# A change to a kernel

A Trainium2 kernel in raw Bass. Each change is traced through the code before it is run; then its result is given, and at the end why.

## The inputs

From the reference program:

~~~python
D_MODEL = 1024
BATCH = 1
SEQ = 512
DEPTH = 1
N_META = 16
BLOCK = 128
PAD = BLOCK - N_META
HEAD_DIM = 64
N_HEADS_A = 8
N_KV_A = 2
GROUP_A = N_HEADS_A // N_KV_A
WINDOW = 128
N_HEADS_B = 8
T5_BUCKETS = 32
T5_MAX_DIST = 128
PEER_HEADS = 8
PEER_NKEYS = 128
PEER_EXPERTS = PEER_NKEYS * PEER_NKEYS
PEER_DQ = 256
PEER_TOPK = 16
PEER_CHUNK = 128
LN_EPS = 1e-5
NEG = -1e30
DEEPNORM_ALPHA = (2 * DEPTH) ** 0.25
DEEPNORM_BETA = (8 * DEPTH) ** -0.25
FORGET_BIAS = 3.0
W_QA = N_HEADS_A * HEAD_DIM
W_KA = N_KV_A * HEAD_DIM
W_B = N_HEADS_B * HEAD_DIM
IN_SIZES = (W_QA, W_KA, W_KA, W_B, W_B, W_B, N_HEADS_B, D_MODEL, D_MODEL)
IN_VALUE_COLS = (False, False, True, False, False, True, False, False, False)
IN_COLS = W_QA + 2 * W_KA + 3 * W_B + N_HEADS_B + 2 * D_MODEL
kernel_name = 'hybrid_swa_fox_peer_block'
_drawn_inputs = setup_inputs
def setup_inputs(seed: int = 0) -> dict:
    key = jax.random.key(seed)
    ks = jax.random.split(key, 24)
    f32 = jnp.float32
    D = D_MODEL
    beta = DEEPNORM_BETA
    nrm = lambda k, shape, s: jax.random.normal(k, shape, f32) * s
    x = nrm(ks[0], (BATCH, SEQ, D), 1.0)
    meta_tokens = nrm(ks[1], (N_META, D), 1.0)
    emb_ln_g = 1.0 + nrm(ks[2], (D,), 0.02)
    emb_ln_b = nrm(ks[3], (D,), 0.02)
    rel_bias = nrm(ks[4], (T5_BUCKETS, N_HEADS_A), 0.5)
    in_keys = jax.random.split(ks[5], len(IN_SIZES))
    w_in = jnp.concatenate(
        [nrm(kk, (DEPTH, D, n), D ** -0.5 * (beta if isv else 1.0))
         for kk, n, isv in zip(in_keys, IN_SIZES, IN_VALUE_COLS)], axis=-1)
    b_in = nrm(ks[6], (DEPTH, IN_COLS), 0.02)
    f0 = W_QA + 2 * W_KA + 3 * W_B
    b_in = b_in.at[:, f0:f0 + N_HEADS_B].add(FORGET_BIAS)
    attn_sinks = nrm(ks[7], (DEPTH, N_HEADS_A), 0.5)
    w_pa = nrm(ks[8], (DEPTH, W_QA, D), W_QA ** -0.5 * beta)
    w_pb = nrm(ks[9], (DEPTH, W_B, D), W_B ** -0.5 * beta)
    w_o = nrm(ks[10], (DEPTH, D, D), D ** -0.5 * beta)
    ln1_g = 1.0 + nrm(ks[11], (DEPTH, D), 0.02)
    ln1_b = nrm(ks[12], (DEPTH, D), 0.02)
    peer_wq = nrm(ks[13], (DEPTH, D, PEER_HEADS * PEER_DQ), D ** -0.5)
    peer_subkeys = nrm(ks[14], (DEPTH, PEER_HEADS, 2, PEER_NKEYS, PEER_DQ // 2), (PEER_DQ // 2) ** -0.5)
    peer_u = nrm(ks[15], (DEPTH, PEER_EXPERTS, D), D ** -0.5 * beta)
    peer_v = nrm(ks[16], (DEPTH, PEER_EXPERTS, D), beta)
    ln2_g = 1.0 + nrm(ks[17], (DEPTH, D), 0.02)
    ln2_b = nrm(ks[18], (DEPTH, D), 0.02)
    return {'x': x, 'meta_tokens': meta_tokens, 'emb_ln_g': emb_ln_g, 'emb_ln_b': emb_ln_b,
            'rel_bias': rel_bias, 'w_in': w_in, 'b_in': b_in, 'attn_sinks': attn_sinks,
            'w_pa': w_pa, 'w_pb': w_pb, 'w_o': w_o, 'ln1_g': ln1_g, 'ln1_b': ln1_b,
            'peer_wq': peer_wq, 'peer_subkeys': peer_subkeys, 'peer_u': peer_u, 'peer_v': peer_v,
            'ln2_g': ln2_g, 'ln2_b': ln2_b}
def setup_inputs(seed=0):
    import zlib
    import numpy as np
    out = dict(_drawn_inputs(seed))
    spreads = {}
    factors = {'meta_tokens': 21.143,
     'rel_bias': 3.852,
     'attn_sinks': 64.0,
     'ln2_g': 8.243,
     'ln2_b': 8.334}
    for name, (base, spread) in spreads.items():
        noise = np.random.default_rng([zlib.crc32(name.encode()), seed]).standard_normal(out[name].shape)
        drawn = base * np.exp(spread * noise) if base else spread * noise
        out[name] = __import__('jax').numpy.asarray(drawn.astype(out[name].dtype))
    for name, factor in factors.items():
        out[name] = (out[name] * factor).astype(out[name].dtype)
    return out
~~~

## The kernel

This version passes the check below. Parts that the changes do not touch are left out, as marked.

~~~python
from contextlib import ExitStack
import numpy as np
import concourse.bass as bass
from concourse import mybir
P = 128
D = 1024
SEQ = 512
META = 16
COLS = SEQ + META
HALF = COLS // 2
KT = D // P
NBLK = SEQ // P
HEADS = 8
HD = 64
NKEYS = 128
TOPK = 16
BUCKETS = 32
EPS = 1e-5
ALPHA = 2.0 ** 0.25
NEG = -1e30
LOWEST = -3.0e38
GATE_SCALE = 2.0 ** 15
RING = 4
N_PROJ = 19
N_MERGE = 24
N_OUT = 8
N_PQ = 16
FIRST_MERGE = N_PROJ
N_GATE = 2 * (KT - 1)
FIRST_MIX = FIRST_MERGE + N_GATE
FIRST_OUT = FIRST_MERGE + N_MERGE
FIRST_PQ = FIRST_OUT + N_OUT
FIRST_U = FIRST_PQ + N_PQ
FIRST_V = FIRST_U + NKEYS
UNITS = 2 * NBLK * HEADS
EXTRA = 16
PARTS = P // EXTRA
DENSE = SEQ - P - EXTRA
LAST = FIRST_V + NKEYS
PADDED = 64
CHUNK = 8
BATCHES = DENSE // CHUNK
STORED = 16
STORES = DENSE // STORED
VGROUP = 8
GATHERS = 7
SLOTS = HEADS * TOPK
MORE = SLOTS // PARTS
COLUMNS = SLOTS + MORE
NEAR, FAR_COLS = 4, 4
CANDS = NEAR * TOPK + (TOPK - NEAR) * FAR_COLS
DECODE = [4, 16, 48, 84]
TURN = [None, 21, 57, 93]
BATCH_AT = [23 + 2 * b for b in range(16)] + [59 + 2 * b for b in range(16)] + [95 + b for b in range(14)]
LOW_BY_ACT = 32
SEARCHES = sorted([(FIRST_PQ + 4 + 2 * h, FIRST_PQ + 5 + 2 * h, 0, h) for h in range(HEADS)] +
# ... lines 57 to 59 left out
UNIT_FIRST = [first for first, _, _, _ in SEARCHES]
UNIT_SECOND = [second for _, second, _, _ in SEARCHES]
DOT, AXPY = 0, 1
HALF_SLOTS = SLOTS // 2
ITEMS = ([(DOT, j) for j in range(HALF_SLOTS)] +
# ... lines 65 to 69 left out
DOTS_DONE = [max(i + 1 for i, it in enumerate(ITEMS) if it == (DOT, j)) for j in range(COLUMNS)]
COEF = 16
# ... lines 72 to 78 left out
    for at in DECODE:
# ... lines 80 to 82 left out
    for at in BATCH_AT:
# ... lines 84 to 87 left out
    for at in TURN[1:]:
# ... lines 89 to 102 left out
AHEAD = 3
ITEMS_AT = [0]
# ... lines 105 to 110 left out
ALU = mybir.AluOpType
ACT = mybir.ActivationFunctionType
AX = mybir.AxisListType
C_ID, C_MASK, C_IOTA, C_IOTA16, C_EPS, C_ONE, C_SUM = 0, 128, 256, 384, 400, 401, 402
C_COLS = 402 + EXTRA
class Chain:
    def __init__(self, eng, sem):
        self.eng, self.sem, self.n, self.past = eng, sem, 0, 0
    def mark(self, ins):
        ins.then_inc(self.sem, 1)
        self.n += 1
    def settle(self):
        self.eng.wait_ge(self.sem, self.n + self.past)
    def settle_apart(self, memset, spare):
        self.settle()
        memset(spare, 0.0)
    def link(self, ins):
        self.mark(ins)
        self.settle()
    def loop(self, i, each):
        self.start, self.each, self.past = self.n, each, i * each
    def end(self, times):
        assert self.n - self.start == self.each, (self.n - self.start, self.each)
        self.n = self.start + self.each * times
        self.past = 0
def unit_of(u):
    window = u < UNITS // 2
    n, h = (u % (UNITS // 2)) // HEADS, u % HEADS
    tile, half = (h % 4, h // 4) if window else (h // 2, h % 2)
    return window, n, h, tile, half
def pieces_of(u):
    window, n, _, _, _ = unit_of(u)
    if window:
        return [(0, META, None), (META, P, 0)] if n == 0 else [(0, P, n - 1), (P, P, n)]
    return [(0, META, None)] + [(META + P * b, P, b) for b in range(n + 1)]
def width_of(u):
    c, k, _ = pieces_of(u)[-1]
    return c + k
PAIRED = UNITS // 2
STEPS = [(u, u + 1) for u in range(0, PAIRED, 2)] + [(u,) for u in range(PAIRED, UNITS)]
N_STEPS = len(STEPS)
def placed(s):
    return [(u, i * width_of(u)) for i, u in enumerate(STEPS[s])]
def pieces_at(s):
    return [(u, first + c, keys, b) for u, first in placed(s) for c, keys, b in pieces_of(u)]
def has_meta(s):
    return sum(b is None for _, _, _, b in pieces_at(s))
TILES = [4] * 16 + [2] * 16 + [3, 3, 2, 2, 2, 2, 2, 0] + [0] * 8
def tiles_before(s):
    return sum(TILES[:s])
def slab_ended(s):
    done, before = tiles_before(s + 1) // KT, tiles_before(s) // KT
    return done - 1 if 0 <= s < N_STEPS and done > before else None
def block_ended(s):
    return STEPS[s][-1] // HEADS if 0 <= s < N_STEPS and STEPS[s][-1] % HEADS == HEADS - 1 else None
def build(nc, x, meta, consts, buckets, outside, norm_cols, b_cols, rel_bias, sinks, w_proj, w_merge, w_out,
          w_pq, subkeys, u_exp, v_exp, u_rows, norm_rows, out):
    ctx = ExitStack()
    with ctx:
        def sem(name):
            return ctx.enter_context(nc.semaphore(name))
        def place(stack, **specs):
            return [stack.enter_context(nc.sbuf_tensor(n, s, t)) for n, (s, t) in specs.items()]
# ... lines 174 to 178 left out
        ident = cst[:, C_ID:C_ID + P]
# ... lines 180 to 189 left out
        acc, = place(ctx, acc=([P, KT, SEQ], F32))
# ... lines 191 to 194 left out
            vT, logf = place(s, vT=([P, 5, COLS], F32), logf=([HEADS, 6, COLS], F32))
        with ExitStack() as s:
            oT_hi, oT_lo = place(s, oT_hi=([P, 2, 4, SEQ], F32R), oT_lo=([P, 2, 4, SEQ], F32R))
            with ExitStack() as t:
                kaT, qbT, kbT = place(t, kaT=([P, COLS], F32), qbT=([P, 4, SEQ], F32), kbT=([P, 4, COLS], F32))
                vN, vM = place(t, vN=([P, NBLK, 640], F32), vM=([META, 640], F32))
                ckB, cq = place(t, ckB=([P, HEADS, COLS], F32), cq=([P, NBLK, HEADS], F32))
                pexp, pT, pM = place(t, pexp=([P, 2, COLS], F32), pT=([P, 2, SEQ], F32), pM=([META, 2, 2, P], F32))
                nmax, rsum, sexp, snk = place(t, nmax=([P, UNITS], F32), rsum=([P, 2, UNITS], F32),
                                              sexp=([P, UNITS], F32), snk=([P, 2, HEADS], F32))
                with ExitStack() as v:
                    relb, buck, wrow = place(v, relb=([BUCKETS, HEADS], F32), buck=([BUCKETS, 3 * P], F32),
                                             wrow=([HEADS, 2, 3 * P], F32))
                early_gates, = place(t, early_gates=([P, N_GATE // 2, SEQ], F32))
            gate, mix = place(s, gate=([P, 2, 2, SEQ], F32), mix=([P, 2, 2, SEQ], F32))
            m_hi, m_lo = place(s, m_hi=([P, KT, SEQ], F32R), m_lo=([P, KT, SEQ], F32R))
        with ExitStack() as s:
            diag, unit_h = place(s, diag=([P, 2 * NBLK, P], F32), unit_h=([P, 2, SEQ], F32))
            stats1, mv1, rs1 = place(s, stats1=([P, NBLK, 12], F32), mv1=([P, NBLK, 2], F32), rs1=([P, 5, NBLK], F32))
        with ExitStack() as s:
            h_row, y_row = place(s, h_row=([P, D], F32), y_row=([P, D], F32))
            y_more, = place(s, y_more=([P, D], F32))
            dots, coef, idx, g_row = place(s, dots=([P, COLUMNS], F32), coef=([P, COLUMNS], F32),
                                           idx=([P, COLUMNS], U32), g_row=([P, COLUMNS], F32))
            idx_last, = place(s, idx_last=([P, SLOTS], U32))
            keys, best, gsum = place(s, keys=([P, 2, SLOTS], F32), best=([P, 2, SLOTS], F32), gsum=([P, 3, HEADS], F32))
            iabT, gT_hi, gT_lo, iota_h = place(s, iabT=([P, P // CHUNK, 2, CHUNK], F16), gT_hi=([P, P], F16),
                                                   gT_lo=([P, P], F32), iota_h=([P, NKEYS, 2], F16))
            stats2, mv2, rs2 = place(s, stats2=([P, NBLK, 12], F32), mv2=([P, NBLK, 2], F32), rs2=([P, 5, NBLK], F32))
            with ExitStack() as t:
                now, rest, cand, topv = place(t, now=([P, 2, 2, NKEYS], F32), rest=([P, 2 * NKEYS], F32),
                                              cand=([P, CANDS], F32), topv=([P, 2, TOPK], F32))
                topi, flat, pos = place(t, topi=([P, 2, 2, SLOTS], U32), flat=([P, 2, SLOTS], U32), pos=([P, 4, SLOTS], U32))
                posh, far, toph, iota_t = place(t, posh=([P, 4, SLOTS], F16), far=([P, SLOTS], F16), toph=([P, 2, SLOTS, 2], F16),
                                           iota_t=([P, TOPK, TOPK], F16))
            with ExitStack() as t:
                gel_in, = place(t, gel_in=([P, RING, DENSE], F32))
# ... lines 232 to 241 left out
                    hotG_hi=([P, 2, CHUNK // 2, NKEYS, 2], F16), hotG_lo=([P, 2, CHUNK // 2, NKEYS, 2], F16))
                gates, = place(t, gates=([P, 2, NKEYS, STORED], F32))
            with ExitStack() as t:
                act_t, act_hi, act_lo = place(t, act_t=([P, RING, DENSE], F32), act_hi=([P, RING, DENSE], F32R),
                                              act_lo=([P, RING, DENSE], F32R))
                gate_even, _, gate_odd = place(t, gate_even=([P, STORES, VGROUP * STORED], F32),
                                               gate_pad=([P, PADDED], F32),
                                               gate_odd=([P, STORES, VGROUP * STORED], F32))
                gate_in = (gate_even, gate_odd)
        h_more = acc[:, :, 0:P]
        eq = y_more[:, :].bitcast(F16).rearrange("p (h j i) -> p h j i", h=HEADS, i=TOPK)
        psS = ctx.enter_context(nc.psum_tensor("psS", [P, 2, 2 * SEQ], F32))
        psT = ctx.enter_context(nc.psum_tensor("psT", [P, 2 * SEQ], F32))
        psO = ctx.enter_context(nc.psum_tensor("psO", [P, 2, SEQ], F32))
        banks = [psS[:, 0, 0:SEQ], psS[:, 0, SEQ:], psS[:, 1, 0:SEQ], psS[:, 1, SEQ:],
                 psT[:, 0:SEQ], psT[:, SEQ:], psO[:, 0, :], psO[:, 1, :]]
        def out_bank(m):
            return (m + 4) % KT
        wide = [psS[:, 0, :], psS[:, 1, :], psT[:, :], psO[:, :, :].rearrange("p o q -> p (o q)")]
        w_dram = nc.dram_tensor("w_dram", [P, HEADS, 3 * P], F32).ap()
        c_dram = nc.dram_tensor("c_dram", [HEADS, COLS], F32).ap()
        sc_dram = nc.dram_tensor("sc_dram", [NBLK, P, 2 * HEADS * NKEYS], F32).ap()
        gelu_dram = nc.dram_tensor("gelu_dram", [NKEYS, P, DENSE], F32).ap()
        gates_dram = nc.dram_tensor("gates_dram", [NKEYS // VGROUP, P, STORES, VGROUP * STORED], F32).ap()
        idx_dram = nc.dram_tensor("idx_dram", [EXTRA, SLOTS], U32).ap()
        g_dram = nc.dram_tensor("g_dram", [EXTRA, SLOTS], F32).ap()
        v_rows = v_exp.rearrange("b a d -> (b a) d")
        cst_in, bias_in, x_in, keys_in = sem("cst_in"), sem("bias_in"), [sem(f"x_in{t}") for t in range(5)], sem("keys_in")
        landed = [sem(f"landed{r}") for r in range(RING)]
        hi_done, lo_done, slab_used = sem("hi_done"), sem("lo_done"), sem("slab_used")
        std_done, norm_done, turned, xT_done, hT_hi_done, hT_lo_done = (
            sem("std_done"), sem("norm_done"), sem("turned"), sem("xT_done"), sem("hT_hi_done"), sem("hT_lo_done"))
        evacuated = sem("evacuated")
        z_done, soft_done, c_done, c_out, ck_in, c_turned = (
            sem("z_done"), sem("soft_done"), sem("c_done"), sem("c_out"), sem("ck_in"), sem("c_turned"))
        w_mm, w_done, w_stored, biasA_in = sem("w_mm"), sem("w_done"), sem("w_stored"), sem("biasA_in")
        v_turned, v_ready = sem("v_turned"), sem("v_ready")
# ... lines 279 to 282 left out
        gate_done, mix_done, m_hi_done, m_lo_done = sem("gate_done"), sem("mix_done"), sem("m_hi_done"), sem("m_lo_done")
        r_done, h_done = sem("r_done"), sem("h_done")
        r_turned, r_stats_done, var1_done, std1_done = sem("r_turned"), sem("r_stats_done"), sem("var1_done"), sem("std1_done")
# ... lines 286 to 307 left out
        act_step, dve_step = sem("act_step"), sem("dve_step")
        block = ctx.enter_context(nc.Block())
        def staging(q):
            return (q + STORES) % 2
        stores_of = [sum(staging(q) == r for q in range(STORES)) for r in range(2)]
        def slab_source(n):
            if n < FIRST_MERGE:
                return w_proj[n]
            if n < FIRST_OUT:
                return w_merge[n - FIRST_MERGE]
            if n < FIRST_PQ:
                return w_out[n - FIRST_OUT]
            if n < FIRST_U:
                return w_pq[n - FIRST_PQ]
            if n < FIRST_V:
                return u_exp[n - FIRST_U]
            return v_exp[n - FIRST_V]
        def load(sp, n):
            if n >= RING:
                sp.wait_ge(lo_done, n - RING + 1)
            sp.dma_start(raw[:, n % RING, :], slab_source(n)).then_inc(landed[n % RING], 16)
        def split_hi(act, n):
            act.wait_ge(landed[n % RING], 16 * (n // RING + 1))
            if n >= RING:
                act.wait_ge(slab_used, n - RING + 1)
            nc.scalar.activation(hi[:, n % RING, :], raw[:, n % RING, :], ACT.Copy).then_inc(hi_done, 1)
        def split_lo(dve, n):
            dve.wait_ge(hi_done, n + 1)
            nc.vector.tensor_tensor(lo[:, n % RING, :], raw[:, n % RING, :], hi[:, n % RING, :].bitcast(F32),
                                    ALU.subtract).then_inc(lo_done, 1)
        def pq_bank(q):
            return banks[(0, 2, 6, 7)[q]] if q < 4 else banks[2 * (q % 2)]
        def split_product(out_ap, w_h, w_l, x_h, x_l, start, stop):
            nc.tensor.matmul(out_ap, w_h, x_l, start=start, stop=False)
            nc.tensor.matmul(out_ap, w_l, x_h, start=False, stop=False)
            return nc.tensor.matmul(out_ap, w_h, x_h, start=False, stop=stop)
        def slab_parts(slot, k):
            return hi[:, slot, k * P:(k + 1) * P], lo[:, slot, k * P:(k + 1) * P]
        def gate_input(v):
            half = N_GATE // 2
            return early_gates[:, v, :] if v < half else late_gates[:, v - half, :]
        def exp_count(s):
            return sum(2 if unit_of(u)[0] else 1 for step in STEPS[:s + 1] for u in step)
        def meta_count(s):
            return sum(has_meta(t) > 0 for t in range(s + 1))
        @block.sync
        def _(sp):
# ... lines 355 to 366 left out
            for n in range(RING, LAST):
# ... lines 368 to 392 left out
                if v == 20:
                    sp.wait_ge(slab_used, FIRST_V)
                    sp.dma_start(gain_shift[:, :, :].rearrange("p r d -> p (r d)"),
                                 norm_rows.rearrange("r d -> (r d)").partition_broadcast(P)).then_inc(rows_in, 16)
# ... lines 397 to 431 left out
        def _(act):
# ... lines 433 to 452 left out
            for b in range(NBLK + 1):
                act.wait_ge(v_turned, b + 1)
                if b < NBLK:
                    nc.scalar.activation(vN[:, b, :], psS[:, b % 2, 0:640], ACT.Copy).then_inc(v_ready, 1)
                else:
                    nc.scalar.activation(vM[:, :], psT[0:META, 0:640], ACT.Copy).then_inc(v_ready, 1)
            for s in range(N_STEPS + 4):
# ... lines 460 to 472 left out
                if v is not None:
                    act.wait_ge(slab_used, FIRST_MERGE + v + 1)
                    tile = N_PROJ + 8 * (v % 2) + v // 2
                    nc.scalar.activation(gate_input(v), psS[:, v % 2, SEQ:], ACT.Identity,
# ... lines 477 to 496 left out
            for m in range(KT):
# ... lines 498 to 503 left out
                else:
                    for j in range(3):
                        n = FIRST_MIX + m + j
                        split_hi(act, n + AHEAD)
                        if j < 2:
                            act.wait_ge(slab_used, n + 1)
                            nc.scalar.activation(gate[:, m % 2, j, :], psS[:, m % 2, j * SEQ:(j + 1) * SEQ], ACT.Sigmoid,
                                                 bias=bcol[:, N_PROJ + 8 * j + m:N_PROJ + 8 * j + m + 1]).then_inc(gate_done, 1)
                act.wait_ge(mix_done, m + 1)
                nc.scalar.activation(m_hi[:, m, :], mix[:, m % 2, 0, :], ACT.Copy).then_inc(m_hi_done, 1)
            for m in range(N_OUT):
                split_hi(act, FIRST_OUT + m + AHEAD)
            act.wait_ge(var1_done, 1)
            nc.scalar.activation(rs1[:, 0, :], mv1[:, :, 1], ACT.Sqrt, bias=eps).then_inc(std1_done, 1)
            act.wait_ge(rs1_done, 1)
            for t in range(NBLK):
                nc.scalar.activation(diag[:, NBLK + t, :], ident, ACT.Copy, scale=rs1[:, 4, t:t + 1]).then_inc(shift_done, 1)
            for k in range(KT):
                act.wait_ge(unit_done, k + 1)
# ... lines 523 to 529 left out
            for q in range(N_PQ + 1):
                if q < N_PQ:
                    n = FIRST_PQ + q
                    split_hi(act, n + AHEAD)
                    act.wait_ge(slab_used, n + 1)
                    if q >= 2:
                        act.wait_ge(sc_mm, q - 1)
                    nc.scalar.activation(pq_hi[:, q % 2, :], pq_bank(q), ACT.Copy).then_inc(pq_hi_done, 1)
                if q >= 1:
                    act.wait_ge(sc_mm, q)
                    if q >= 3:
                        act.wait_ge(sc_out[(q - 1) % 2], 16 * ((q - 1) // 2))
                    nc.scalar.activation(sc[:, (q - 1) % 2, :], banks[4 + (q - 1) % 4], ACT.Copy).then_inc(sc_done, 1)
            def gate_exp(t):
                act.wait_ge(less_done, t + 1)
                nc.scalar.activation(best[:, t % 2, :], best[:, t % 2, :], ACT.Exp).then_inc(g_exp_done, 1)
            def rows_of_first_block():
                act.wait_ge(row_turned, 1)
                nc.scalar.activation(h_row[:, :], wide[2], ACT.Copy)
                nc.scalar.activation(h_more, wide[3].rearrange("p (k d) -> p k d", k=KT), ACT.Copy)
                nc.scalar.activation(y_row[:, :], wide[2], ACT.Copy, scale=ALPHA).then_inc(row_done, 1)
            def evacuate_batch(b):
                act.wait_ge(G_mm, b + 1)
                chunk, part = b // (STORED // CHUNK), b % (STORED // CHUNK)
                if part == 0 and chunk >= 2:
                    act.wait_ge(first_out[staging(chunk)], 16 * (chunk // 2))
                    act.wait_ge(gates_out[staging(chunk)], 16 * (chunk // 2))
                nc.scalar.activation(gates[:, staging(chunk), :, part * CHUNK:(part + 1) * CHUNK],
                                     wide[2 + b % 2].rearrange("p (c b) -> p b c", c=CHUNK), ACT.Copy,
                                     scale=1.0 / GATE_SCALE).then_inc(G_act, 1)
            def store_chunk(q):
                act.wait_ge(G_act, (q + 1) * (STORED // CHUNK))
                r = staging(q)
                for groups, sent in ((slice(0, 2), first_out), (slice(2, NKEYS // VGROUP), gates_out)):
                    act.dma_start(gates_dram[groups, :, q, :].rearrange("g a k -> a g k"),
                                  gates[:, r, groups.start * VGROUP:groups.stop * VGROUP, :].rearrange(
                                      "a (g b) t -> a g (b t)", b=VGROUP)).then_inc(sent[r], 16)
            def hot_low_parts(b):
                r, at = b % 2, b * CHUNK % P
                act.wait_ge(hotAB_done, b + 1)
                for c in range(CHUNK):
                    last = nc.scalar.activation(hotG_lo[:, r, c // 2, :, c % 2], hotAB[:, r, CHUNK // 2 + c // 2, :, c % 2],
                                                ACT.Copy,
                                                scale=gT_lo[:, at + c:at + c + 1])
                last.then_inc(hot_lo_done, 1)
            def store_last_block():
                act.wait_ge(g_done, NBLK - 1)
                act.dma_start(idx_dram, idx_last[P - EXTRA:P, :]).then_inc(more_out, 16)
                act.dma_start(g_dram, best[P - EXTRA:P, (NBLK - 1) % 2, :]).then_inc(more_out, 16)
            def load_more():
                act.wait_ge(more_out, 32)
                act.dma_start(idx[:, SLOTS:COLUMNS], idx_dram.rearrange("t (s c) -> (t s) c", s=PARTS)).then_inc(
                    more_idx_in, 16)
                act.dma_start(g_row[:, SLOTS:COLUMNS], g_dram.rearrange("t (s c) -> (t s) c", s=PARTS)).then_inc(
                    more_g_in, 16)
            def gelu_of_dots(c):
                act.wait_ge(item_done, DOTS_DONE[COEF * (c + 1) - 1])
                cols = slice(COEF * c, COEF * (c + 1))
                nc.scalar.activation(coef[:, cols], dots[:, cols], ACT.Gelu).then_inc(coef_done, 1)
            def norm_of_row_std(cols):
                nc.scalar.activation(rs2[:, 0, cols], mv2[:, cols, 1], ACT.Sqrt, bias=eps).then_inc(std2_done, 1)
# ... lines 591 to 596 left out
            for s in range(2 * NKEYS):
                v = s - NKEYS
                if v + AHEAD >= 0 and v + AHEAD < NKEYS:
                    w = v + AHEAD
                    act.wait_ge(act_done, w + 1)
                    if w >= RING:
                        act.wait_ge(slab_used, FIRST_V + w - RING + 1)
                    nc.scalar.activation(act_hi[:, w % RING, :], act_t[:, w % RING, :], ACT.Copy).then_inc(ahi_done, 1)
                if s < NKEYS:
                    act.wait_ge(slab_used, FIRST_U + s + 1)
                    if s >= RING:
                        act.wait_ge(gelu_out[s % RING], 16 * (s // RING))
                    nc.scalar.activation(gelu[:, s % RING, :], banks[s % RING][:, 0:DENSE], ACT.Gelu).then_inc(gelu_done, 1)
                if s + RING < 2 * NKEYS:
                    split_hi(act, FIRST_U + s + RING)
# ... lines 612 to 618 left out
                if s in TURN:
                    act.wait_ge(idx_turned, TURN.index(s))
                    nc.scalar.activation(gT_hi[:, :], banks[5][:, 0:P], ACT.Copy, scale=GATE_SCALE).then_inc(gT_hi_done, 1)
                if (stored_chunks + 1) * (STORED // CHUNK) <= evacuated_batches:
                    store_chunk(stored_chunks)
# ... lines 624 to 641 left out
        def _(dve):
            own = Chain(dve, dve_step)
            V = nc.vector
            def newton(y, var, t1):
                own.link(V.tensor_tensor(t1, y, y, ALU.mult))
                own.link(V.scalar_tensor_tensor(t1, var, EPS, t1, ALU.add, ALU.mult))
                own.link(V.tensor_scalar(t1, t1, -0.5, 1.5, ALU.mult, ALU.add))
                own.link(V.tensor_tensor(y, y, t1, ALU.mult))
# ... lines 650 to 680 left out
            for n in range(N_PROJ):
                split_lo(dve, n + AHEAD)
                dve.wait_ge(slab_used, n + 1)
                bias = bcol[:, n:n + 1]
                def halves(v):
                    return v.rearrange("p (b c) -> p b c", b=2)
# ... lines 687 to 692 left out
                if 1 <= n <= 4 or 7 <= n <= 10:
                    dst = (qaT[:, n - 1, :] if n <= 4 else qbT[:, n - 7, :])
                    V.tensor_scalar(dst, psS[:, n % 2, 0:SEQ], bias, HD ** -0.5, ALU.add, ALU.mult).then_inc(evacuated, 1)
                else:
                    dst = kaT[:, :] if n == 5 else vT[:, 0, :] if n == 6 else (
# ... lines 698 to 718 left out
            for s in range(N_STEPS + 4):
# ... lines 720 to 722 left out
                def sum_done():
                    if last_step:
                        dve.wait_ge(exp_done, exp_count(s - 1))
                        if unit_of(u0)[0]:
                            r0 = rsum[:, 0, u0:u1]
                            own.mark(V.tensor_tensor(r0, r0, sexp[:, u0:u1], ALU.add))
                def invert_sum():
                    if last_step:
                        own.mark(V.reciprocal(rsum[:, 1, u0:u1], rsum[:, 0, u0:u1]))
                if s < N_STEPS:
                    u, count = STEPS[s][0], len(STEPS[s])
                    window, n, h, tile, half = unit_of(u)
                    L = width_of(u)
                    S = psS[:, s % 2, 0:count * L].rearrange("p (g k) -> p g k", g=count)
# ... lines 737 to 762 left out
                if last_step:
                    for v, first in placed(s - 1):
                        probs = pexp[:, (s - 1) % 2, first:first + width_of(v)]
                        ins = V.tensor_scalar(probs, probs, rsum[:, 1, v:v + 1], None, ALU.mult)
                    ins.then_inc(p_done, 1)
                v = slab_ended(s - 1)
                if v is not None:
# ... lines 770 to 773 left out
                    cols = slice((w % NBLK) * P, (w % NBLK + 1) * P)
                    V.tensor_tensor(oT_lo[:, w // NBLK, :, cols], psO[:, w % 2, :].rearrange("p (t q) -> p t q", t=4),
                                    oT_hi[:, w // NBLK, :, cols].bitcast(F32), ALU.subtract).then_inc(o_lo_done, 1)
            for m in range(KT):
                last = FIRST_MIX + m if m < KT - 1 else FIRST_OUT - 1
                for n in range(FIRST_MIX + m, last + 1):
                    split_lo(dve, n + AHEAD)
                dve.wait_ge(slab_used, last + 1)
                dve.wait_ge(gate_done, 2 * m + 2)
                if m >= 2:
                    dve.wait_ge(m_hi_done, m - 1)
                for j in range(2):
                    own.mark(V.tensor_tensor(mix[:, m % 2, j, :], banks[4 + 2 * (m % 2) + j], gate[:, m % 2, j, :], ALU.mult))
                own.settle()
                V.tensor_tensor(mix[:, m % 2, 0, :], mix[:, m % 2, 0, :], mix[:, m % 2, 1, :], ALU.add).then_inc(mix_done, 1)
                dve.wait_ge(m_hi_done, m + 1)
                V.tensor_tensor(m_lo[:, m, :], mix[:, m % 2, 0, :], m_hi[:, m, :].bitcast(F32),
                                ALU.subtract).then_inc(m_lo_done, 1)
            def half_stats(c):
                dve.wait_ge(r_turned, c + 1)
                for t in range(NBLK):
                    ins = V.bn_stats(stats1[:, t, 6 * c:6 * c + 6], banks[4 + t])
                    if t < NBLK - 1:
                        own.mark(ins)
                ins.then_inc(r_stats_done, 1)
                dve.wait_ge(r_stats_done, c + 1)
            for m in range(KT):
                split_lo(dve, FIRST_OUT + m + AHEAD)
                own.link(V.tensor_tensor(acc[:, m, :], hT_hi[:, m, 0:SEQ].bitcast(F32), hT_lo[:, m, 0:SEQ].bitcast(F32),
                                         ALU.add))
                dve.wait_ge(slab_used, FIRST_OUT + m + 1)
                V.scalar_tensor_tensor(acc[:, m, :], acc[:, m, :], ALPHA, psS[:, m % 2, 0:SEQ],
                                       ALU.mult, ALU.add).then_inc(r_done, 1)
                if m == KT // 2 + 1:
                    half_stats(0)
            half_stats(1)
            for t in range(NBLK):
                own.mark(V.bn_aggr(mv1[:, t, :], stats1[:, t, :]))
            own.settle()
            V.tensor_copy(rs1[:, 1, :], mv1[:, :, 1]).then_inc(var1_done, 1)
            dve.wait_ge(var1_done, 1)
            dve.wait_ge(std1_done, 1)
            own.link(V.reciprocal(rs1[:, 3, :], rs1[:, 0, :]))
            newton(rs1[:, 3, :], rs1[:, 1, :], rs1[:, 2, :])
            V.scalar_tensor_tensor(rs1[:, 4, :], mv1[:, :, 0], -1.0, rs1[:, 3, :], ALU.mult, ALU.mult).then_inc(rs1_done, 1)
            for t in range(NBLK):
                V.tensor_scalar(diag[:, t, :], ident, rs1[:, 3, t:t + 1], None, ALU.mult).then_inc(diag_done, 1)
            dve.wait_ge(spread_done, 2)
            for k in range(KT + 1):
                if k < KT:
                    own.link(V.tensor_tensor(acc[:, k, :], acc[:, k, :], banks[1], ALU.mult))
                    if k >= 2:
                        dve.wait_ge(h_done, k - 1)
                    V.tensor_tensor(unit_h[:, k % 2, :], acc[:, k, :], banks[3], ALU.add).then_inc(unit_done, 1)
                if k >= 1:
                    dve.wait_ge(h_done, k)
                    V.tensor_tensor(hT_lo[:, k - 1, 0:SEQ], acc[:, k - 1, :], hT_hi[:, k - 1, 0:SEQ].bitcast(F32),
                                    ALU.subtract).then_inc(hT_lo_done, 1)
            dve.wait_ge(sk_hi_done, 1)
            V.tensor_tensor(sk_lo[:, :, :], sk_raw[:, :, :], sk_hi[:, :, :].bitcast(F32), ALU.subtract).then_inc(sk_done, 1)
            def top_first(k):
# ... lines 835 to 843 left out
                for p in range(2):
# ... lines 845 to 848 left out
                    else:
                        ins.then_inc(now_used, 1)
                dve.wait_ge(now_used, k + 1)
                own.settle_apart(V.memset, spare[:, :])
# ... lines 853 to 878 left out
            def heads_of(v):
                return v.rearrange("p (u k) -> p u k", k=TOPK)
# ... lines 881 to 900 left out
            def decode(t, p):
# ... lines 902 to 918 left out
                else:
                    ins.then_inc(decoded, 1)
            def gate_weights(t):
                dve.wait_ge(g_exp_done, t + 1)
# ... lines 923 to 928 left out
                if 0 < t < NBLK - 1:
                    ins.then_inc(g_done, 1)
                    return
                number = keys[:, 0, :] if t == 0 else rest[:, 0:SLOTS]
# ... lines 933 to 938 left out
            def turned_keys(t):
                dve.wait_ge(idx_turned, t)
                if t > 1:
                    dve.wait_ge(hot_lo_done, (t - 1) * (P // CHUNK))
                own.mark(V.tensor_copy(iabT[:, :, 0, :], banks[4][:, 0:P].rearrange("p (b c) -> p b c", c=CHUNK)))
                own.mark(V.tensor_copy(iabT[:, :, 1, :], banks[4][:, P:2 * P].rearrange("p (b c) -> p b c", c=CHUNK)))
                dve.wait_ge(gT_hi_done, t)
                own.mark(V.scalar_tensor_tensor(gT_lo[:, :], banks[5][:, 0:P], GATE_SCALE, gT_hi[:, :],
                                                ALU.mult, ALU.subtract))
                own.settle()
# ... lines 949 to 953 left out
                def spread(v):
                    return v.rearrange("p (q c) -> p q c", c=2).unsqueeze(2).to_broadcast([P, v.shape[1] // 2, NKEYS, 2])
# ... lines 956 to 965 left out
            def weights_of_dots(c):
                dve.wait_ge(coef_done, c + 1)
                if COEF * c == SLOTS:
                    dve.wait_ge(more_g_in, 16)
                cols = slice(COEF * c, COEF * (c + 1))
                own.mark(V.tensor_tensor(coef[:, cols], coef[:, cols], g_row[:, cols], ALU.mult))
# ... lines 972 to 993 left out
            def at_position(n):
                for k in range(NBLK * HEADS):
                    if UNIT_FIRST[k] == n:
                        top_first(k)
                    if UNIT_SECOND[k] == n:
                        top_second(k)
# ... lines 1000 to 1012 left out
            for s in range(2 * NKEYS):
# ... lines 1014 to 1016 left out
                if 0 <= v + AHEAD < NKEYS:
# ... lines 1018 to 1029 left out
                    V.tensor_tensor(act_t[:, w % RING, :].rearrange("p (q t) -> p q t", t=STORED),
                                    gel_in[:, w % RING, :].rearrange("p (q t) -> p q t", t=STORED),
                                    gate_in[g % 2][:, :, at:at + STORED], ALU.mult).then_inc(act_done, 1)
                if 0 <= v + 2 < NKEYS:
                    w = v + 2
                    dve.wait_ge(ahi_done, w + 1)
                    if w >= RING:
                        dve.wait_ge(slab_used, FIRST_V + w - RING + 1)
                    V.tensor_tensor(act_lo[:, w % RING, :], act_t[:, w % RING, :], act_hi[:, w % RING, :].bitcast(F32),
                                    ALU.subtract).then_inc(alo_done, 1)
# ... lines 1040 to 1056 left out
            def row_stats(t, source):
                for c in range(2):
                    own.mark(V.bn_stats(stats2[:, t, 6 * c:6 * c + 6], source[:, c * 512:(c + 1) * 512]))
                own.settle()
                own.mark(V.bn_aggr(mv2[:, t, :], stats2[:, t, :]))
            def row_var(cols):
                own.settle()
                V.tensor_copy(rs2[:, 1, cols], mv2[:, cols, 1]).then_inc(var2_done, 1)
            def row_gain(t, source):
                own.mark(V.scalar_tensor_tensor(tok[:, t, :], source, mv2[:, t, 0:1], gain_shift[:, 0, :],
                                                ALU.subtract, ALU.mult))
            def row_rs(cols, count):
                dve.wait_ge(var2_done, count)
                dve.wait_ge(std2_done, count)
                own.link(V.reciprocal(rs2[:, 3, cols], rs2[:, 0, cols]))
                newton(rs2[:, 3, cols], rs2[:, 1, cols], rs2[:, 2, cols])
            def row_shift(t):
                V.scalar_tensor_tensor(tok[:, t, :], tok[:, t, :], rs2[:, 3, t:t + 1], gain_shift[:, 1, :],
                                       ALU.mult, ALU.add).then_inc(tok_done, 1)
# ... lines 1076 to 1096 left out
        def _(pe):
            mm, turn = nc.tensor.matmul, nc.tensor.transpose
            def slab(n, slot, out_ap, x_h, x_l, ks, ends=(True, True)):
                for a, (k, kx) in enumerate(ks):
                    wh, wl = slab_parts(slot, k)
                    last = split_product(out_ap, wh, wl, x_h(kx), x_l(kx), ends[0] and a == 0,
                                         ends[1] and a == len(ks) - 1)
                return last
            def tokens(k):
                return hT_hi[:, k, 0:SEQ]
            def tokens_lo(k):
                return hT_lo[:, k, 0:SEQ]
# ... lines 1109 to 1111 left out
            for k in range(KT):
# ... lines 1113 to 1116 left out
                turn(psS[:, k % 2, SEQ:COLS], xin[0:META, NBLK, k * P:(k + 1) * P],
                     ident[0:META, 0:META]).then_inc(turned, 1)
            pe.wait_ge(bias_in, 64)
            mm(psO[0:HEADS, 0, 0:3 * P], relb[:, :], buck[:, :], start=True, stop=True).then_inc(w_mm, 1)
            pe.wait_ge(xT_done, KT)
            for n in range(N_PROJ):
# ... lines 1123 to 1127 left out
                else:
                    for b in range(2):
# ... lines 1130 to 1136 left out
                        last = slab(n, n % RING, psS[:, n % 2, b * SEQ:b * SEQ + HALF], lambda k: hT_hi[:, k, half],
                                    lambda k: hT_lo[:, k, half], all_k)
                last.then_inc(slab_used, 1)
                if n == 6:
                    pe.wait_ge(c_done, 1)
# ... lines 1142 to 1156 left out
            def key_runs(u):
                runs = []
                for c, width, b in pieces_of(u):
                    k = 0 if b is None else META + b * P
                    if runs and runs[-1][2] == k:
                        runs[-1] = (*runs[-1][:2], k + width)
                    else:
                        runs.append((c, k, k + width))
                c, k0, k1 = runs[-1]
                if c + k1 - k0 > SEQ:
                    runs[-1:] = [(c, k0, k0 + SEQ - c), (SEQ, k0 + SEQ - c, k1)]
                return runs
            for s in range(-1, N_STEPS + 2):
# ... lines 1170 to 1183 left out
                for done in range(tiles_before(max(s, 0)), tiles_before(s + 1)):
# ... lines 1185 to 1191 left out
                    if k == KT - 1:
                        last.then_inc(slab_used, 1)
                if 1 <= s <= N_STEPS:
                    pe.wait_ge(p_done, s)
# ... lines 1196 to 1208 left out
                if s >= 2:
# ... lines 1210 to 1212 left out
                    for u in STEPS[s - 2]:
# ... lines 1214 to 1221 left out
                        for a, (_, _, b) in enumerate(pieces):
# ... lines 1223 to 1226 left out
                            else:
                                last = mm(dst, vN[:, b, f:f + HD], pT[:, s % 2, at:at + P], **ends)
                                at += P
                    last.then_inc(pv_mm, 1)
            pe.wait_ge(o_lo_done, 2 * NBLK)
            for m in range(KT):
                for j in (range(3) if m == KT - 1 else (2,)):
                    n = FIRST_MIX + m + (j if m == KT - 1 else 0)
                    pe.wait_ge(lo_done, n + 1)
                    if j < 2:
                        last = slab(n, n % RING, psS[:, m % 2, j * SEQ:(j + 1) * SEQ], tokens, tokens_lo, all_k)
                    else:
                        if m >= 2:
                            pe.wait_ge(mix_done, m - 1)
                        for e in range(2):
                            last = slab(n, n % RING, banks[4 + 2 * (m % 2) + e], lambda k: oT_hi[:, e, k, :],
                                        lambda k: oT_lo[:, e, k, :], [(4 * e + k, k) for k in range(4)])
                    last.then_inc(slab_used, 1)
            pe.wait_ge(ones_set, 1)
            def turn_sum(k):
                pe.wait_ge(r_done, k + 1)
                if k == KT // 2:
                    pe.wait_ge(r_stats_done, 1)
                for t in range(NBLK):
                    at = k % (KT // 2) * P
                    last = turn(banks[4 + t][:, at:at + P], acc[:, k, t * P:(t + 1) * P], ident)
                if k % (KT // 2) == KT // 2 - 1:
                    last.then_inc(r_turned, 1)
            pe.wait_ge(gate_done, 2 * KT)
            for m in range(N_OUT):
                n = FIRST_OUT + m
                pe.wait_ge(lo_done, n + 1)
                pe.wait_ge(m_lo_done, KT)
                if m >= 2:
                    pe.wait_ge(r_done, m - 1)
                slab(n, n % RING, psS[:, m % 2, 0:SEQ], lambda k: m_hi[:, k, :], lambda k: m_lo[:, k, :],
                     all_k).then_inc(slab_used, 1)
                if m >= 1:
                    turn_sum(m - 1)
            turn_sum(KT - 1)
            for part, (done, bank) in enumerate(((diag_done, 1), (shift_done, 3))):
                pe.wait_ge(done, NBLK)
                for t in range(NBLK):
                    last = mm(banks[bank][:, t * P:(t + 1) * P], ones[:, :], diag[:, part * NBLK + t, :],
                              start=True, stop=True)
                last.then_inc(spread_done, 1)
            for q in range(3):
                pe.wait_ge(lo_done, FIRST_PQ + q + 1)
            for k in range(KT):
                pe.wait_ge(hT_lo_done, KT + k + 1)
                for q in range(3):
                    n = FIRST_PQ + q
                    last = slab(n, n % RING, pq_bank(q), tokens, tokens_lo, [(k, k)], ends=(k == 0, k == KT - 1))
                    if k == KT - 1:
                        last.then_inc(slab_used, 1)
            for q in range(3, N_PQ + 1):
                if q < N_PQ:
                    n = FIRST_PQ + q
                    pe.wait_ge(lo_done, n + 1)
                    if q >= 4:
                        pe.wait_ge(pq_lo_done, q - 1 if q >= 6 else q - 3)
                    slab(n, n % RING, pq_bank(q), tokens, tokens_lo, all_k).then_inc(slab_used, 1)
                for c in ((0, 1) if q == 3 else (2, 3) if q == 4 else (q - 1,)):
                    pe.wait_ge(sk_done, 1)
# ... lines 1291 to 1298 left out
            def dense(k):
                return hT_hi[:, k, P:P + DENSE]
            def dense_lo(k):
                return hT_lo[:, k, P:P + DENSE]
            def gate_matrices(b):
                r = b % 2
                pe.wait_ge(hot_done, b + 1)
                pe.wait_ge(hot_lo_done, b + 1)
                if b >= 2:
                    pe.wait_ge(G_act, b - 1)
                for c in range(CHUNK):
                    dst = banks[4 + 2 * r + c // 4][:, (c % 4) * P:(c % 4 + 1) * P]
                    q, s = c // 2, c % 2
                    mm(dst, hotAB[:, r, q, :, s], hotG_hi[:, r, q, :, s], start=True, stop=False)
                    last = mm(dst, hotAB[:, r, q, :, s], hotG_lo[:, r, q, :, s], start=False, stop=True)
                last.then_inc(G_mm, 1)
            def turn_keys(t):
                pe.wait_ge(g_done, t)
                pe.wait_ge(row_done, 1)
                if t > 1:
                    pe.wait_ge(G_act, (t - 1) * (P // CHUNK))
                turn(banks[4][:, 0:P], keys[:, 0, :], ident)
                turn(banks[4][:, P:2 * P], keys[:, 1, :], ident)
                turn(banks[5][:, 0:P], best[:, t % 2, :], ident).then_inc(idx_turned, 1)
            pe.wait_ge(sc_done, N_PQ)
            batch = 0
            for s in range(NKEYS):
                n = FIRST_U + s
                pe.wait_ge(lo_done, n + 1)
                if s >= RING:
                    pe.wait_ge(gelu_done, s - RING + 1)
                slab(n, n % RING, banks[s % RING][:, 0:DENSE], dense, dense_lo, all_k).then_inc(slab_used, 1)
                if s == 0:
                    for k in range(KT):
# ... lines 1333 to 1343 left out
            for v in range(NKEYS):
# ... lines 1345 to 1363 left out
                if v < NKEYS - 1:
                    last.then_inc(slab_used, 1)
            for k in range(KT):
                pe.wait_ge(y_added, max(k + 1, 6))
# ... lines 1368 to 1389 left out
def tiles(w):
    k, f = w.shape
    return w.reshape(k // P, P, f // P, P).transpose(2, 1, 0, 3)
def kernel(x, meta_tokens, emb_ln_g, emb_ln_b, rel_bias, w_in, b_in, attn_sinks, w_pa, w_pb, w_o,
# ... lines 1394 to 1409 left out
    both = np.stack([tiles(win[:, ga:ga + D]), tiles(win[:, gb:gb + D]),
                     np.concatenate([tiles(a["w_pa"][0].reshape(HEADS, HD, D)[order].reshape(512, D)),
                                     tiles(a["w_pb"][0])], axis=2)], axis=1)
# ... lines 1413 to 1418 left out
    ins = {
        "x": a["x"][0], "meta": a["meta"], "consts": cst, "buckets": hot, "outside": outside, "norm_cols": norm_cols,
        "b_cols": b_cols, "rel_bias": a["rel"], "sinks": a["sinks"][0],
        "w_proj": w_proj.reshape(N_PROJ, P, D), "w_merge": w_merge,
        "w_out": tiles(a["w_o"][0]).reshape(N_OUT, P, D), "w_pq": tiles(a["wq"][0]).reshape(N_PQ, P, D),
        "subkeys": a["sk"][0].reshape(2 * HEADS, NKEYS, P).transpose(2, 0, 1),
# ... lines 1425 to 1431 left out
    for name, v in ins.items():
        v = np.ascontiguousarray(v)
        arrays[f"in_{name}"] = v
        args.append(nc.dram_tensor(f"in_{name}", v.shape, mybir.dt.from_np(v.dtype), kind="ExternalInput").ap())
    out = nc.dram_tensor("out_0", (SEQ, D), F32, kind="ExternalOutput").ap()
# ... lines 1437 to 1440 left out
~~~

## The check

Each version is built for the chip and then run in the instruction-level simulator with its race detector on. The run must end, and the outputs must be finite and agree with the reference within bounds. A version can fail by a data race, a semaphore race, a deadlock, NaN or inf, wrong values, a read of memory that it has not written, or a refusal by the build. The simulator fills memory that was never written with NaN and refuses most reads of bytes that still belong to an earlier tile. The race detector takes semaphore waits and drains, with what follows from them, as order. Queue order serves between TensorE's matmuls and transposes, except in the row-tile case below; on another engine it does not order a compute instruction's write after an earlier compute instruction's read, whatever the distance. It also counts as data races, when nothing orders them, two engines on one PSUM bank and 32-partition quadrant, reads included; two matmuls from different row tiles of one tiling mode into one bank and quadrant; and two Pool instructions in which different Q7 cores both read or both write the same 16 partitions, the cores being counted from each operand's start partition. A wait on an engine's compute instruction covers its earlier compute instructions. Most reads of SBUF or PSUM bytes last written under another tensor's name are refused, padding included.

## Change 1, to the kernel above

~~~diff
--- before.py
+++ after.py
@@ -210,7 +210,7 @@
             m_hi, m_lo = place(s, m_hi=([P, KT, SEQ], F32R), m_lo=([P, KT, SEQ], F32R))
         with ExitStack() as s:
             diag, unit_h = place(s, diag=([P, 2 * NBLK, P], F32), unit_h=([P, 2, SEQ], F32))
-            stats1, mv1, rs1 = place(s, stats1=([P, NBLK, 12], F32), mv1=([P, NBLK, 2], F32), rs1=([P, 5, NBLK], F32))
+            stats1, mv1, rs1 = place(s, stats1=([P, NBLK, 24], F32), mv1=([P, NBLK, 2], F32), rs1=([P, 5, NBLK], F32))
         with ExitStack() as s:
             h_row, y_row = place(s, h_row=([P, D], F32), y_row=([P, D], F32))
             y_more, = place(s, y_more=([P, D], F32))
@@ -789,24 +789,25 @@
                 dve.wait_ge(m_hi_done, m + 1)
                 V.tensor_tensor(m_lo[:, m, :], mix[:, m % 2, 0, :], m_hi[:, m, :].bitcast(F32),
                                 ALU.subtract).then_inc(m_lo_done, 1)
-            def half_stats(c):
+            def quarter_stats(c):
                 dve.wait_ge(r_turned, c + 1)
                 for t in range(NBLK):
-                    ins = V.bn_stats(stats1[:, t, 6 * c:6 * c + 6], banks[4 + t])
+                    ins = V.bn_stats(stats1[:, t, 6 * c:6 * c + 6],
+                                     banks[4 + t][:, c % 2 * (SEQ // 2):(c % 2 + 1) * (SEQ // 2)])
                     if t < NBLK - 1:
                         own.mark(ins)
                 ins.then_inc(r_stats_done, 1)
-                dve.wait_ge(r_stats_done, c + 1)
             for m in range(KT):
                 split_lo(dve, FIRST_OUT + m + AHEAD)
                 own.link(V.tensor_tensor(acc[:, m, :], hT_hi[:, m, 0:SEQ].bitcast(F32), hT_lo[:, m, 0:SEQ].bitcast(F32),
                                          ALU.add))
+                if m >= 3 and m % 2 == 1:
+                    quarter_stats((m - 3) // 2)
                 dve.wait_ge(slab_used, FIRST_OUT + m + 1)
                 V.scalar_tensor_tensor(acc[:, m, :], acc[:, m, :], ALPHA, psS[:, m % 2, 0:SEQ],
                                        ALU.mult, ALU.add).then_inc(r_done, 1)
-                if m == KT // 2 + 1:
-                    half_stats(0)
-            half_stats(1)
+            quarter_stats(3)
+            dve.wait_ge(r_stats_done, 4)
             for t in range(NBLK):
                 own.mark(V.bn_aggr(mv1[:, t, :], stats1[:, t, :]))
             own.settle()
@@ -1245,22 +1246,25 @@
             pe.wait_ge(ones_set, 1)
             def turn_sum(k):
                 pe.wait_ge(r_done, k + 1)
-                if k == KT // 2:
-                    pe.wait_ge(r_stats_done, 1)
+                if k >= KT // 2 and k % 2 == 0:
+                    pe.wait_ge(r_stats_done, k // 2 - 1)
                 for t in range(NBLK):
                     at = k % (KT // 2) * P
                     last = turn(banks[4 + t][:, at:at + P], acc[:, k, t * P:(t + 1) * P], ident)
-                if k % (KT // 2) == KT // 2 - 1:
+                if k % 2 == 1:
                     last.then_inc(r_turned, 1)
             pe.wait_ge(gate_done, 2 * KT)
             for m in range(N_OUT):
                 n = FIRST_OUT + m
                 pe.wait_ge(lo_done, n + 1)
-                pe.wait_ge(m_lo_done, KT)
                 if m >= 2:
                     pe.wait_ge(r_done, m - 1)
-                slab(n, n % RING, psS[:, m % 2, 0:SEQ], lambda k: m_hi[:, k, :], lambda k: m_lo[:, k, :],
-                     all_k).then_inc(slab_used, 1)
+                for k in range(KT):
+                    if m == 0:
+                        pe.wait_ge(m_lo_done, k + 1)
+                    last = slab(n, n % RING, psS[:, m % 2, 0:SEQ], lambda k: m_hi[:, k, :], lambda k: m_lo[:, k, :],
+                                [(k, k)], ends=(k == 0, k == KT - 1))
+                last.then_inc(slab_used, 1)
                 if m >= 1:
                     turn_sum(m - 1)
             turn_sum(KT - 1)
~~~

### Trace

1. Hunks in order.
 - `stats1` grows from `[P, NBLK, 12]` to `[P, NBLK, 24]`, which adds 192 bytes per partition.
 - On DVE, `half_stats(c)` becomes `quarter_stats(c)`. It reads 256 columns of banks 4 to 7, writes six columns of `stats1`, and loses its trailing `dve.wait_ge(r_stats_done, c + 1)`.
 - The DVE output loop calls the quarters at m = 3, 5, 7, before that trip's `slab_used` wait and `r_done` increment. Quarter 3 and a wait for `r_stats_done` 4 follow the loop.
 - On PE, `turn_sum` waits for `r_stats_done` at k = 4 and 6, and `r_turned` rises at each odd k.
 - The PE output loop replaces `m_lo_done >= KT` with a wait per k at m = 0, and issues the slab one k at a time.

2. `stats1` layout. Each t has four groups of six, and c = 0..3 writes columns 0-5, 6-11, 12-17, 18-23, filling all 24 before `bn_aggr` reads them. Every group counts 256 values, so the combined mean and variance cover 1024.

 Placement: `diag` takes 8*128*4 = 4096 bytes and `unit_h` 4096, so `stats1` starts 8192 bytes into its scope. It, `mv1` and `rs1` stay inside the 16384 bytes that `oT_hi` held in the sibling scope. Could the first statistics write land while PE still reads `oT_hi`? DVE already passed `dve.wait_ge(slab_used, last + 1)` with last = FIRST_OUT - 1, so every merge matmul is complete.

3. The removed same-engine wait. Does `bn_aggr` read statistics that are still in flight? `dve.wait_ge(r_stats_done, 4)` waits for the final `bn_stats` of quarter 3, and a wait on an engine's compute instruction covers its earlier compute instructions, including those marked on `own`. The quarters write disjoint columns. This closes.

4. Slab by k at m = 0. PE waits for `m_lo_done` 1, 2, ..., 8 before the products of k = 0..7. `m_lo[:, k, :]` is written after `dve.wait_ge(m_hi_done, m + 1)`, so both parts of slice k are ready.

 The start flag is set only at k = 0 and the stop flag only at k = 7, and the three products per k keep their order, so one accumulation group remains. Is bank 0 still being read by ScalarE at that start? `pe.wait_ge(gate_done, 2 * KT)` precedes the loop and covers the sigmoids and ScalarE's earlier compute, the `Exp` reads of bank 0 included. For m ≥ 1 all of `m_lo` is known ready from trip 0. That also places the mix reads of banks 4 to 7 before `turn_sum(0)`, which PE issues at m = 1.

5. Progress.
 - `turn_sum(1)` runs on PE at m = 2, needs `r_done` 2, and raises `r_turned` to 1. DVE asks for 1 at m = 3, having already issued `r_done` 1 to 3.
 - `turn_sum(3)` runs on PE at m = 4, needs `r_done` 4 from DVE m = 3, and gives `r_turned` 2. DVE asks for 2 at m = 5.
 - `turn_sum(5)` runs on PE at m = 6, needs `r_done` 6 from DVE m = 5, and gives `r_turned` 3. DVE asks for 3 at m = 7.
 - `turn_sum(7)` needs `r_done` 8 and gives 4, which quarter 3 awaits after the loop.
 
 The waits at k = 4 and 6 ask for `r_stats_done` 1 and 2, raised at DVE m = 3 and 5. No cycle appears.

6. Overwriting of the halves. Slices k = 0, 1 fill columns 0 to 255 of each of banks 4 to 7, k = 2, 3 fill 256 to 511, k = 4, 5 reuse the first half, and k = 6, 7 the second. k = 4 waits until quarter 0 has been read and k = 6 until quarter 1 has. By address, no unread value is lost.

7. By bank: can a transpose write the other half of a bank while DVE reads this half? Take quarter 0. DVE at m = 3 issues, after `r_turned` 1, `V.bn_stats(... banks[4 + t][:, 0:256])` for t = 0..3 on all 128 partitions.

 PE, after `turn_sum(1)` at m = 2, goes to m = 3. Its waits are `lo_done` FIRST_OUT + 4 (raised by DVE `split_lo` at m = 0) and `r_done` 2. It issues the slab, then `turn_sum(2)`, whose only wait is `r_done` 3. That is raised by DVE's `scalar_tensor_tensor` at m = 2, before quarter 0 begins. The test `k >= KT // 2 and k % 2 == 0` is false at k = 2.

 `turn_sum(2)` then writes `banks[4 + t][:, 256:384]`. No wait puts it after the `bn_stats` reads, and quarter 0's `r_turned` 1 covers only `turn_sum(0)` and `turn_sum(1)`. The two are unordered on banks 4 to 7, all quadrants.

8. Could a later wait order them? `turn_sum(3)` waits for `r_done` 4, which DVE issues after quarter 0, but that lies behind `turn_sum(2)` on PE. On the DVE side, the next wait in m = 3, `slab_used` FIRST_OUT + 4, comes after quarter 0 and signals the slab before `turn_sum(2)`. Nothing closes it.

9. Middle and last trips. Quarter 1 (DVE m = 5) reads columns 256 to 511, while `turn_sum(4)` needs only `r_done` 5 and `r_stats_done` 1, both available earlier, and writes columns 0 to 127 of the same banks. Quarter 2 (DVE m = 7) stands likewise against `turn_sum(6)`, which needs `r_done` 7 and `r_stats_done` 2. Quarter 3 follows `turn_sum(7)`, and the next PE work, the spread matmuls, writes banks 1 and 3. So three of the four quarters are exposed.

10. Does disjointness of columns excuse it? The Trainium skill's PSUM page says two engines on one bank and 32-partition quadrant collide even at disjoint columns, and that PSUM must be guarded by bank and quadrant rather than by address. The check counts the pair as a data race.

11. Weighing. Statistics, sizes, accumulation groups and progress all hold by the printed lines. The halves are protected by address only: quarter 0 against `turn_sum(2)` is met first, and no semaphore orders it on any schedule. The forecast is a data race by PSUM bank conflict between VectorE reads and TensorE transposes.

Verdict before the run: it fails with a data race (chance of passing: 4 in 100).

### Result

The version failed with a data race.

~~~text
PsumBankConflict: PSUM bank conflict (core 0): DVE READ(psT) and the earlier PE WRITE(psT) both use PSUM bank 4, partitions 0-31, and nothing orders them: the earlier instruction is PE instruction #1895 and engine DVE is only synchronized with PE instructions through #1870.
Prior Instruction I-12900 :  PE Matmult wait:S[r_done]>=3 out=[dt.float32@psT_set+256:[[1024, 128], [1, 128]]] in=[dt.float32@cst_set:[[418, 128], [1, 128]], dt.float32@acc_set+1024:[[4096, 128], [1, 128]]] start_tensor_calc=True stop_tensor_calc=True is_transpose=True tile_size=(128, 128) tile_position=(0, 0) 
Current Instruction I-6420 : DVE BNStats wait:S[r_turned]>=1 out=[dt.float32@stats1_set:[[96, 128], [1, 6]]] in=[dt.float32@psT_set:[[1024, 128], [1, 256]]]  update:S[dve_step]++1
~~~

## Trying a fix

Step 7 found this: quarter 0's `BNStats` reads `psT` bank 4 after `r_turned` 1, while `turn_sum(2)`, waiting only on `r_done` 3, writes at offset 256. Step 9 adds quarters 1 and 2. Each even-k turn must await the preceding quarter's statistics.

~~~diff
--- before.py
+++ after.py
@@ -1247,6 +1247,6 @@
             def turn_sum(k):
                 pe.wait_ge(r_done, k + 1)
-                if k >= KT // 2 and k % 2 == 0:
-                    pe.wait_ge(r_stats_done, k // 2 - 1)
+                if k >= 2 and k % 2 == 0:
+                    pe.wait_ge(r_stats_done, k // 2)
                 for t in range(NBLK):
                     at = k % (KT // 2) * P
~~~

`turn_sum(2)`, `turn_sum(4)` and `turn_sum(6)` now follow quarters 0, 1 and 2, which read all four banks. The new risk is a cycle, but each quarter needs only `r_turned` from the previous PE trip and stands before its own `slab_used` wait. The next quarter's increment also follows PE's wait through `r_turned`. What remains is a fault hidden behind the first, such as one in the per-k slab waits or in `bn_aggr` over 24 columns. Chance of passing: 91 in 100.

The patched version passed the check.

The run confirms that the three even-k waits remove the race and that no deadlock follows; it tested no hunk of change 1 alone, and the patched version was not run on a chip. The patch cures the fault and gives up the overlap of each even-k turn with the preceding quarter. Calling quarters 0 to 2 one DVE trip earlier, ahead of that trip's `r_done`, would order them too. The forecast's "each quarter ... stands before its own `slab_used` wait" holds for quarters 0 to 2; quarter 3 follows the loop.

## Why change 1 failed

The deciding rule, from the check and the Trainium skill's PSUM page, is that two engines may not be unordered on one bank and 32-partition quadrant, disjoint columns included.

In the passing kernel `half_stats(0)` read the banks only once k = 3 had been turned, and `turn_sum(4)` waited for those reads.

A chip can be harmed too: the page measured such collisions as error 1004 with wrong reads (this kernel on a chip: not run).

The trace in hindsight. The forecast was right. Step 7 decided it, and step 10 supplied the bank rule. Step 9's further pairs, quarter 1 with `turn_sum(4)` and quarter 2 with `turn_sum(6)`, are not named by the message; the patched version orders them too, with waits for `r_stats_done` 2 and 3. It keeps the wider `stats1`, the removed DVE wait and the per-k `m_lo_done` waits, so steps 2 to 4 hold in the simulator.

To carry over. When a PSUM evacuation is split into finer pieces so that one half of a bank is read while the other is filled, check the waits by bank and quadrant rather than by column: each write by one engine and each read by another on the same bank and quadrant must be ordered, one way or the other, whatever columns they touch.
